# Two gated feed-forwards around a recurrent and convolution mixer, with norms

A Trainium2 kernel in Tile, and a series of changes to it. Each change is traced through the code, then its result is given.

The kernel streams weight blocks into SBUF by DMA from the sync queue. ScalarE copies each block to a float32r high part, VectorE subtracts to get the low part, and TensorE accumulates high-high, low-high and high-low products in eight PSUM banks. In each feed-forward the first column block uses the unnormalised transposed activations `xT`; the other ten gate and up blocks go two at a time through `seven`, which forms a two-by-two block product of units 0 and 1 from seven products and adds units 2 and 3 with `usual`. `normalise` builds `units` by scaling the plain copies `vs` in place with `norm.bc`, and `sums` prepares the combined operands in `sf`. The mixer between the feed-forwards spreads its elementwise work through `defer` and `pump`. Tile derives all waits from the traced reads and writes, and gives slots of the tags `big` (10), `keep` (13) and `ps` (8) at each tile's first write.

## The inputs

The reference program's inputs, by name, type and shape:

~~~text
x: float32 [1, 256, 2048]
ffn1_norm: float32 [1, 2048]
ffn1_w_gate: float32 [1, 2048, 5632]
ffn1_w_up: float32 [1, 2048, 5632]
ffn1_w_down: float32 [1, 5632, 2048]
mix_norm: float32 [1, 2048]
w_in: float32 [1, 2048, 5120]
lru_conv_w: float32 [1, 4, 1024]
lru_conv_b: float32 [1, 1024]
lru_w_a: float32 [1, 8, 128, 128]
lru_b_a: float32 [1, 8, 128]
lru_w_i: float32 [1, 8, 128, 128]
lru_b_i: float32 [1, 8, 128]
lru_lambda: float32 [1, 1024]
sc_conv_w: float32 [1, 3, 1024]
lru_out_norm: float32 [1, 1024]
sc_out_norm: float32 [1, 1024]
w_out: float32 [1, 2048, 2048]
ffn2_norm: float32 [1, 2048]
ffn2_w_gate: float32 [1, 2048, 5632]
ffn2_w_up: float32 [1, 2048, 5632]
ffn2_w_down: float32 [1, 5632, 2048]
final_norm: float32 [2048]
~~~

## The kernel

This version passes the check below.

~~~python
import math
from collections import deque
from contextlib import ExitStack
import concourse.bass as bass
import concourse.tile as tile
from concourse import mybir
from concourse._compat import with_exitstack
from concourse.masks import make_identity
F32 = mybir.dt.float32
F32R = mybir.dt.float32r
AF = mybir.ActivationFunctionType
ALU = mybir.AluOpType
AX = mybir.AxisListType
P = 128
D = 2048
S = 256
FF = 5632
NT = S // P
KD = D // P
KF = FF // P
CW = 512
NC_D = D // CW
UK = 4
NH = 8
EPS = 1e-6
SQRT_FLOOR = 2.0**-114
class Engine:
    pinned = False
    def __init__(self, tc, engine):
        self.tc, self.engine = tc, engine
    def __getattr__(self, name):
        def call(*args, **kwargs):
            ins = getattr(self.engine, name)(*args, **kwargs)
            return self.tc.keep_in_program_order(ins) if Engine.pinned else ins
        return call
@with_exitstack
def hybrid_block(ctx: ExitStack, tc: tile.TileContext, a: dict, out: bass.AP):
    nc = tc.nc
    Engine.pinned = False
    dve, act, pe = (Engine(tc, e) for e in (nc.vector, nc.scalar, nc.tensor))
    x = a["x"][0]
    out = out[0]
    pending = deque()
    owed = [0.0]
    def defer(cost, fn):
        pending.append((cost, fn))
    def flush():
        while pending:
            pending.popleft()[1]()
    def pump(budget):
        owed[0] = min(owed[0], 0.0) + budget
        while pending and owed[0] > 0:
            cost, fn = pending.popleft()
            fn()
            owed[0] -= cost
    const = ctx.enter_context(tc.tile_pool(name="const", bufs=1))
    splits = ctx.enter_context(tc.tile_pool(name="splits", bufs=2))
    bigs = ctx.enter_context(tc.tile_pool(name="bigs", bufs=10))
    stream = ctx.enter_context(tc.tile_pool(name="stream", bufs=1, side="right"))
    raws = ctx.enter_context(tc.tile_pool(name="raws", bufs=3, side="right"))
    work = ctx.enter_context(tc.tile_pool(name="work", bufs=2, side="right"))
    psum = ctx.enter_context(tc.tile_pool(name="psum", bufs=8, space=bass.MemoryType.PSUM))
    def bank(name):
        return psum.tile([P, 512], F32, tag="ps", name=name)
    def f32(ap):
        return ap.bitcast(F32)
    xres = stream.tile([P, NT, D], F32, name="xres")
    def load_x(c):
        cs = slice(c * CW, (c + 1) * CW)
        nc.sync.dma_start(xres[:, :, cs], x[:, cs].rearrange("(t p) d -> p t d", p=P))
    ident = const.tile([P, P], F32, name="ident")
    make_identity(nc, ident)
    ones = const.tile([P, P], F32, name="ones")
    dve.memset(ones, 1.0)
    vec = {}
    def load_vectors(group, name, engine):
        n = sum(g[2] for g in group)
        rows = const.tile([n, P], F32, name=f"rows_{name}")
        cols = const.tile([P, n], F32, name=f"cols_{name}")
        at = 0
        for key, ap, k in group:
            engine.dma_start(rows[at : at + k, :], ap.rearrange("(r p) -> r p", p=P))
            vec[key] = cols[:, at : at + k]
            at += k
        def turn():
            pv = bank(f"pv_{name}")
            pe.transpose(pv[:, :n], rows, ident[:n, :n])
            dve.tensor_copy(cols, pv[:, :n])
        return turn
    first_turn = load_vectors([("ffn1_norm", a["ffn1_norm"][0], 16)], "first", nc.sync)
    load_x(0)
    first_turn()
    turns = [
        load_vectors(
            [
                ("mix_norm", a["mix_norm"][0], 16),
                ("ffn2_norm", a["ffn2_norm"][0], 16),
                ("lru_lambda", a["lru_lambda"][0], 8),
                ("lru_conv_b", a["lru_conv_b"][0], 8),
                ("lru_b_a", a["lru_b_a"][0].rearrange("h d -> (h d)"), 8),
                ("lru_b_i", a["lru_b_i"][0].rearrange("h d -> (h d)"), 8),
                ("lru_out_norm", a["lru_out_norm"][0], 8),
                ("sc_out_norm", a["sc_out_norm"][0], 8),
            ],
            "many",
            nc.gpsimd,
        ),
        load_vectors(
            [
                ("lru_conv_w", a["lru_conv_w"][0].rearrange("k d -> (k d)"), 32),
                ("sc_conv_w", a["sc_conv_w"][0].rearrange("k d -> (k d)"), 24),
            ],
            "conv",
            nc.gpsimd,
        ),
    ]
    def big(name):
        return bigs.tile([P, UK, 2 * S], F32R, tag="big", name=name)
    extra = []
    turn_of = {"raw": 0, "split": 0, "hold": False}
    def load(src, name, pieces=((0, UK),), loaded=None, kept=False):
        if kept is None and extra and not turn_of["hold"]:
            turn_of["raw"] += 1
            kept = turn_of["raw"] % 5 > 2
        if kept:
            raw = extra[1].tile([P, UK, CW], F32, tag="kept", name=f"raw_{name}", bufs=2)
        else:
            raw = raws.tile([P, UK, CW], F32, tag="raw", name=f"raw_{name}")
        for i, e in pieces:
            nc.sync.dma_start(raw[:, i:e, :], src[i * P : e * P].rearrange("(j p) c -> p j c", p=P))
            if loaded:
                loaded(i)
        return raw
    def parts_of(raw, name, pieces=((0, 2), (2, UK)), split=None):
        pool, bufs = splits, 2
        if extra:
            turn_of["split"] += 1
            if turn_of["split"] % 3 == 0:
                pool, bufs = extra[0], 1
        hi = pool.tile([P, UK, CW], F32R, tag="hi", name=f"hi_{name}", bufs=bufs)
        lo = pool.tile([P, UK, CW], F32R, tag="lo", name=f"lo_{name}", bufs=bufs)
        for i, e in pieces:
            if split:
                split(i)
            act.copy(hi[:, i:e, :], raw[:, i:e, :])
            if split:
                dve.tensor_tensor(lo[:, i:e, :], raw[:, i:e, :], f32(hi[:, i:e, :]), op=ALU.subtract)
        if not split:
            dve.tensor_tensor(lo, raw, f32(hi), op=ALU.subtract)
        return [(hi[:, j, :], lo[:, j, :]) for j in range(UK)]
    def unit(src, name):
        return parts_of(load(src, name, kept=None), name)
    def stationary(tile, t):
        return [(tile[:, j, t * P : (t + 1) * P], tile[:, j, S + t * P : S + (t + 1) * P]) for j in range(UK)]
    def multiply(targets, blk, apart=False):
        more = dict(skip_group_check=True) if apart else {}
        for ps, st, begin, _ in targets:
            for j in range(UK):
                pe.matmul(ps, st[j][0], blk[j][0], start=begin and j == 0, stop=False, **more)
                pe.matmul(ps, st[j][1], blk[j][0], start=False, stop=False, **more)
        for ps, st, _, end in targets:
            for j in range(UK):
                pe.matmul(ps, st[j][0], blk[j][1], start=False, stop=end and j == UK - 1, **more)
    class Norm:
        def __init__(self, name, gain):
            self.name, self.gain = name, gain
            self.xT = [None] * (KD // UK)
            self.ss = work.tile([P, NT, NC_D], F32, tag="ss", name=f"ss_{name}")
        def squares(self, c, engine=None):
            for t in range(NT):
                x, part = xres[:, t, c * CW : (c + 1) * CW], self.ss[:, t, c : c + 1]
                if engine is dve:
                    junk = work.tile([P, CW], F32, tag="junkv", name=f"junkv_{self.name}_{c}_{t}", bufs=1)
                    dve.scalar_tensor_tensor(junk, x, 1.0, x, op0=ALU.mult, op1=ALU.mult, accum_out=part)
                else:
                    junk = work.tile([P, CW], F32, tag="junk", name=f"junk_{self.name}_{c}_{t}", bufs=1)
                    act.activation(junk, x, AF.Square, accum_out=part)
        def turn(self, ks, plain=None):
            for k in ks:
                pt = bank(f"pt_{self.name}_{k}")[:, :S]
                for t in range(NT):
                    pe.transpose(pt[:, t * P : (t + 1) * P], xres[:, t, k * P : (k + 1) * P], ident)
                g = self.gain[:, k : k + 1]
                if k % UK == 0:
                    self.xT[k // UK] = big(f"xT_{self.name}_{k // UK}")
                xT = self.xT[k // UK][:, k % UK, :]
                hi, lo = xT[:, :S], xT[:, S:]
                act.activation(hi, pt, AF.Copy, scale=g)
                if plain:
                    for t in range(NT):
                        act.activation(plain[t][:, k % UK, :], pt[:, t * P : (t + 1) * P], AF.Copy, scale=g)
                dve.scalar_tensor_tensor(lo, pt, g, f32(hi), op0=ALU.mult, op1=ALU.subtract)
        def later(self, c):
            defer(1.6, lambda: self.turn(range(4 * c, 4 * c + 4)))
            defer(0.1, lambda: self.squares(c))
        def factor(self):
            tot = work.tile([P, NT], F32, tag="tot", name=f"tot_{self.name}")
            dve.reduce_sum(tot, self.ss, axis=AX.X)
            self.r = inv_sqrt(tot, D, self.name)
        def rows(self):
            pb = bank(f"pb_{self.name}")
            for t in range(NT):
                dg = work.tile([P, P], F32, tag="diag", name=f"diag_{self.name}_{t}")
                dve.tensor_scalar(dg, ident, self.r[:, t : t + 1], None, op0=ALU.mult)
                pe.matmul(pb[:, t * P : (t + 1) * P], ones, dg, start=True, stop=True)
            self.bc = work.tile([P, S], F32, tag="bc", name=f"bc_{self.name}")
            dve.tensor_copy(self.bc, pb[:, :S])
    def inv_sqrt(tot, n, name, w=NT):
        def t(tag):
            return work.tile([P, w], F32, tag=f"{tag}{w}", name=f"{tag}_{name}")
        v, s, y, q, r = (t(tag) for tag in "vsyqr")
        dve.tensor_scalar(v, tot, 1.0 / n, EPS, op0=ALU.mult, op1=ALU.add)
        act.activation(s, v, AF.Sqrt)
        dve.reciprocal(y, s)
        dve.scalar_tensor_tensor(q, y, -0.5, y, op0=ALU.mult, op1=ALU.mult)
        dve.tensor_tensor(q, q, v, op=ALU.mult)
        dve.scalar_tensor_tensor(r, q, 1.5, y, op0=ALU.add, op1=ALU.mult)
        return r
    def columns(w, c0, xT, name):
        ps = [bank(f"ps_{name}_{f}") for f in range(4)]
        for u in range(KD // UK):
            blk = unit(w[u * UK * P : (u + 1) * UK * P, c0 : c0 + CW], f"{name}_{u}")
            for part in range(2):
                for j in range(UK):
                    x = xT[u][:, j, :]
                    for f in range(4):
                        wf = blk[j][part][:, f * P : (f + 1) * P]
                        if part == 0:
                            pe.matmul(ps[f], wf, x, start=u == 0 and j == 0, stop=False)
                        else:
                            end = u == KD // UK - 1 and j == UK - 1
                            pe.matmul(ps[f][:, :S], wf, x[:, :S], start=False, stop=end)
            pump(1.5)
        return ps
    def product(w, c, us, y, name, stagger=False, between=None):
        ps = [bank(f"ps_{name}_{t}") for t in range(NT)]
        cs = slice(c * CW, (c + 1) * CW)
        late = []
        for i, u in enumerate(us):
            blk = unit(w[u * UK * P : (u + 1) * UK * P, cs], f"{name}_{u}")
            begin, end = i == 0, i == len(us) - 1
            if stagger and i >= len(us) - 2:
                late.append((u, blk, begin, end))
            else:
                multiply([(ps[t], stationary(y(u), t), begin, end) for t in range(NT)], blk)
            if between:
                between(i)
            pump(1.5)
        for t in range(NT):
            for u, blk, begin, end in late:
                multiply([(ps[t], stationary(y(u), t), begin, end)], blk)
        return ps
    def seven_of(sf, x0, x1, v, spare, parts):
        a11, a12, a21, a22 = v[0, 0], v[0, 1], v[1, 0], v[1, 1]
        parts = iter(parts)
        def split(i, q):
            hi, lo = next(parts)
            act.copy(hi, q)
            dve.tensor_tensor(lo, q, f32(hi), op=ALU.subtract)
            sf[i] = [(hi[:, j, :], lo[:, j, :]) for j in range(UK)]
        sf.update({0: stationary(x0, 0), 1: stationary(x1, 0), 3: stationary(x1, 1)})
        dve.tensor_tensor(spare, a21, a22, op=ALU.add)
        split(4, spare)
        def rest():
            dve.tensor_tensor(a21, a11, a21, op=ALU.subtract)
            dve.tensor_tensor(a11, spare, a11, op=ALU.subtract)
            split(5, a11)
            split(6, a21)
            dve.tensor_tensor(a12, a12, a11, op=ALU.subtract)
            split(2, a12)
        return rest
    def quad(tile):
        return tile.rearrange("p (j c) -> p j c", j=UK)
    def seven(w, rows, cols, sf, xs, name, keep, done, between=None):
        a, c, e, d = (bank(f"ps_{name}_{n}") for n in "aced")
        def get(u, n, kept=False):
            src = w[u * UK * P : (u + 1) * UK * P, cols[n] : cols[n] + CW]
            return load(src, f"{name}_{u}{n}", kept=kept)
        (r0, r1), two = rows, len(xs) > 1
        w11, w12 = get(r0, 0, True), get(r0, 1, True)
        b2, w22 = get(xs[0][0], 1), get(r1, 1)
        b3 = get(xs[1][0], 1) if two else None
        a2, w21 = get(xs[0][0], 0), get(r1, 0)
        a3 = get(xs[1][0], 0) if two else None
        def snap(ps, n):
            s = keep(f"{n}_{name}")
            act.copy(s, ps)
            return s
        def product_of(i, raw, ps, begin=False, end=True):
            multiply([(ps, sf[i], begin, end)], parts_of(raw, f"{name}_p{i}"), True)
        def usual(i, raw, n, *targets):
            blk = parts_of(raw, f"{name}_x{i}{n}")
            multiply([(ps, stationary(xs[i][1], t), b, z) for ps, t, b, z in targets], blk, True)
        product_of(0, w11, a, True)
        s1 = snap(a, "s1")
        dve.tensor_tensor(w11, w12, w11, op=ALU.subtract)
        product_of(4, w11, c, True)
        s5 = snap(c, "s5")
        if between:
            between(0)
        usual(0, b2, 1, (e, 1, True, not two), (c, 0, False, False))
        if between:
            between(1)
        dve.tensor_tensor(w11, w22, w11, op=ALU.subtract)
        product_of(5, w11, a)
        u2 = snap(a, "u2")
        if between:
            between(2)
        if two:
            usual(1, b3, 1, (e, 1, False, True), (c, 0, False, False))
        dve.tensor_tensor(w12, w22, w12, op=ALU.subtract)
        product_of(6, w12, a)
        u3 = snap(a, "u3")
        done(1, 1, e, [u3, s5])
        product_of(2, w22, c)
        done(0, 1, c, [u2])
        usual(0, a2, 0, (d, 0, True, False), (a, 1, False, False))
        dve.tensor_tensor(w11, w21, w11, op=ALU.subtract)
        product_of(3, w11, a, end=not two)
        if two:
            usual(1, a3, 0, (a, 1, False, True), (d, 0, False, False))
        done(1, 0, a, [])
        product_of(1, w21, d)
        done(0, 0, d, [s1])
    def ffn(tag, norm, after, opening=False):
        with (
            tc.tile_pool(name=f"ffn{tag}", bufs=1) as fp,
            tc.tile_pool(name=f"more{tag}", bufs=1, side="right") as mp,
        ):
            extra.extend((fp, mp))
            turn_of["hold"] = True
            wg, wu, wd = (a[f"ffn{tag}_w_{s}"][0] for s in ("gate", "up", "down"))
            def keep(name, dt=F32):
                return fp.tile([P, CW], dt, tag="keep", name=name, bufs=13)
            hidden = {}
            turned = {}
            waiting = []
            def turn_hidden(u, t, h, again):
                if u not in hidden:
                    hidden[u] = big(f"h{tag}_{u}")
                pt = bank(f"ph{tag}_{u}_{t}")
                for j in range(UK):
                    pe.transpose(pt[:, j * P : (j + 1) * P], h[:, j * P : (j + 1) * P], ident)
                pt = pt.rearrange("p (j c) -> p j c", j=UK)
                hi = hidden[u][:, :, t * P : (t + 1) * P]
                lo = hidden[u][:, :, S + t * P : S + (t + 1) * P]
                act.copy(hi, pt)
                dve.tensor_tensor(lo, pt, f32(hi), op=ALU.subtract)
                if again:
                    act.copy(quad(h), pt)
                    turned[u, t] = quad(h)
            def settle():
                while waiting:
                    turn_hidden(*waiting.pop(0))
            units, vs, sf = [], {}, {}
            def room(u):
                for t in range(NT):
                    vs[t, u] = quad(keep(f"v{tag}_{u}_{t}"))
                return {t: vs[t, u] for t in range(NT)}
            def plain(u):
                x = f32(norm.xT[u])
                for t, v in room(u).items():
                    dve.tensor_tensor(
                        v, x[:, :, t * P : (t + 1) * P], x[:, :, S + t * P : S + (t + 1) * P], op=ALU.add
                    )
            def normalise(u):
                if u == len(units):
                    units.append(big(f"x{tag}_{u}"))
                for t in range(NT):
                    hi, lo = (slice(o + t * P, o + (t + 1) * P) for o in (0, S))
                    v = vs[t, u]
                    dve.tensor_tensor(v, v, norm.bc[:, hi].unsqueeze(1).to_broadcast([P, UK, P]), op=ALU.mult)
                    act.copy(units[u][:, :, hi], v)
                    dve.tensor_tensor(units[u][:, :, lo], v, f32(units[u][:, :, hi]), op=ALU.subtract)
            def sums():
                if not left:
                    pair = [big(f"xs{tag}_{i}") for i in range(2)]
                    halves = [(b[:, :, o : o + P], b[:, :, o + P : o + S]) for b in pair for o in (0, S)]
                    left.append(seven_of(sf, units[0], units[1], vs, quad(keep(f"spare{tag}")), halves))
                else:
                    left.pop()()
            left = []
            if opening:
                follow = {
                    (1, "g"): [norm.rows, lambda: plain(0)],
                    (1, "u"): [flush, lambda: normalise(0), lambda: plain(1)],
                    (2, "g"): [lambda: normalise(1), sums],
                    (2, "u"): [lambda: normalise(2), sums],
                    (3, "g"): [lambda: normalise(3)],
                }
            else:
                follow = {
                    (0, "g"): [flush],
                    (0, "u"): [norm.factor, lambda: plain(0)],
                    (1, "g"): [norm.rows, lambda: plain(1), lambda: normalise(0)],
                    (1, "u"): [lambda: normalise(1), sums, lambda: plain(2)],
                    (2, "g"): [lambda: normalise(2), lambda: plain(3)],
                }
            ps = {(m, t): bank(f"ps_{m}{tag}_0_{t}") for m in "gu" for t in range(NT)}
            Engine.pinned = opening
            for u in range(KD // UK):
                for m, w in (("g", wg), ("u", wu)):
                    n = f"{m}{tag}_0_{u}"
                    src = w[u * UK * P : (u + 1) * UK * P, :CW]
                    if opening and (u, m) == (0, "g"):
                        pieces = ((0, 1), (1, 2), (2, 4))
                        raw = load(src, n, pieces, lambda i: load_x(1) if i == 1 else None)
                        blk = parts_of(raw, n, pieces, lambda i: norm.turn((i,) if i < 2 else (2, 3)))
                        for j in range(UK):
                            for t in range(NT):
                                yh, yl = stationary(norm.xT[u], t)[j]
                                pe.matmul(ps[m, t], yh, blk[j][0], start=j == 0, stop=False)
                                pe.matmul(ps[m, t], yl, blk[j][0], start=False, stop=False)
                                pe.matmul(ps[m, t], yh, blk[j][1], start=False, stop=False)
                        continue
                    raw = load(src, n)
                    if opening and (u, m) == (0, "u"):
                        load_x(2)
                        load_x(3)
                    if opening and (u, m) == (0, "u"):
                        norm.squares(0, dve)
                    blk = parts_of(raw, n, ((0, 2), (2, 4)), (lambda i: None) if opening else None)
                    if opening and u < 3 and m == ("u" if u < 2 else "g"):
                        norm.turn(range(4 * u + 4, 4 * u + 8), room(u + 1) if u else None)
                        if u == 0:
                            norm.squares(1)
                            norm.squares(2, dve)
                            norm.squares(3, dve)
                            norm.factor()
                    multiply([(ps[m, t], stationary(norm.xT[u], t), u == 0, u == 3) for t in range(NT)], blk)
                    pump(1.5)
                    if (u, m) == (1, "u"):
                        Engine.pinned = False
                    for fn in follow.get((u, m), ()):
                        fn()
            if not opening:
                units.append(big(f"x{tag}_3"))
            xs = list(enumerate(units))[2:]
            for t in range(NT):
                sg = keep(f"sg{tag}_0_{t}")
                act.activation(sg, ps["g", t], AF.Silu, scale=norm.r[:, t : t + 1])
                dve.scalar_tensor_tensor(sg, ps["u", t], norm.r[:, t : t + 1], sg, op0=ALU.mult, op1=ALU.mult)
                waiting.append((0, t, sg, False))
            turn_of["hold"] = False
            def down(last):
                us = sorted(set(hidden) | {w[0] for w in waiting})
                m, n = us[-2:]
                def update(c, t, *parts):
                    xr = xres[:, t, c * CW : (c + 1) * CW]
                    for p in parts:
                        dve.scalar_tensor_tensor(xr, p, 0.5, xr, op0=ALU.mult, op1=ALU.add)
                    if last:
                        after(c, t)
                for c in (0, 3):
                    end = last and tag == 2 and c == NC_D - 1
                    ps = product(
                        wd, c, us[:-2] + [n, m], hidden.get, f"d{tag}_{m}_{c}", end,
                        (lambda i: settle()) if c == 0 else None,
                    )
                    Engine.pinned = end
                    for t in range(NT):
                        update(c, t, ps[t])
                    if c == 0:
                        sh = {}
                        seven_of(
                            sh, hidden[m], hidden[n],
                            {(t, i): turned[u, t] for t in range(NT) for i, u in ((0, m), (1, n))},
                            quad(keep(f"hspare{tag}_{m}")),
                            [[quad(keep(f"hs{tag}_{m}_{i}_{z}", F32R)) for z in range(2)] for i in range(4)],
                        )()
                        got = {}
                        def add(t, b, ps, tiles):
                            got[t, b] = [ps] + tiles
                            if (0, b) in got and (1, b) in got:
                                for i in range(NT):
                                    update(2 - b, i, *got[i, b])
                        if tag == 1 and m == 5:
                            prepare()
                        seven(wd, (m, n), (2 * CW, CW), sh, [(u, hidden[u]) for u in us[:-2]], f"d{tag}_{m}", keep, add)
                hidden.clear()
                turned.clear()
            for s in range(5):
                cs = (CW + 2 * s * CW, 2 * CW + 2 * s * CW)
                sg = {}
                def total(ps, tiles):
                    for p in tiles[1:]:
                        dve.tensor_tensor(tiles[0], tiles[0], p, op=ALU.add)
                    if not tiles:
                        return ps
                    dve.tensor_tensor(tiles[0], ps, tiles[0], op=ALU.add)
                    return tiles[0]
                def gate(t, n, ps, tiles):
                    g = total(ps, tiles)
                    sg[t, n] = tiles[0] if tiles else keep(f"z{tag}_{s}")
                    act.activation(sg[t, n], g, AF.Silu)
                def up(t, n, ps, tiles):
                    dve.tensor_tensor(sg[t, n], total(ps, tiles), sg[t, n], op=ALU.mult)
                    if (t, n) == (1, 0):
                        settle()
                    waiting.append((1 + 2 * s + n, t, sg[t, n], s % 2 == 0))
                def meanwhile(i):
                    if i == 1:
                        settle()
                    elif s == 0 and not opening:
                        (sums, lambda: normalise(3))[i // 2]()
                seven(wg, (0, 1), cs, sf, xs, f"g{tag}_{s}", keep, gate, meanwhile)
                seven(wu, (0, 1), cs, sf, xs, f"u{tag}_{s}", keep, up)
                if s % 2 == 0:
                    down(s == 4)
            extra.clear()
    def small(name):
        return const.tile([P, NH], F32, name=name)
    sp2, hba, hbi = small("sp2"), small("hba"), small("hbi")
    def prepare():
        for t in turns:
            t()
        lam = vec["lru_lambda"]
        m, e, den, sr, s2, pl = (small(f"lam_{n}") for n in ("abs", "exp", "den", "s", "s2", "poly"))
        act.activation(m, lam, AF.Abs)
        act.activation(e, m, AF.Exp, scale=-1.0)
        dve.tensor_scalar(den, e, 2.0, None, op0=ALU.add)
        dve.reciprocal(den, den)
        dve.tensor_tensor(sr, e, den, op=ALU.mult)
        dve.tensor_tensor(s2, sr, sr, op=ALU.mult)
        dve.tensor_scalar(pl, s2, 2.0 / 17, None, op0=ALU.mult)
        for d in (15, 13, 11, 9, 7, 5, 3):
            dve.scalar_tensor_tensor(pl, pl, 2.0 / d, s2, op0=ALU.add, op1=ALU.mult)
        dve.scalar_tensor_tensor(pl, pl, 2.0, sr, op0=ALU.add, op1=ALU.mult)
        dve.tensor_scalar(sp2, lam, -2.0, 0.0, op0=ALU.mult, op1=ALU.max)
        dve.scalar_tensor_tensor(sp2, pl, 2.0, sp2, op0=ALU.mult, op1=ALU.add)
        dve.tensor_scalar(hba, vec["lru_b_a"], 0.5, None, op0=ALU.mult)
        dve.tensor_scalar(hbi, vec["lru_b_i"], 0.5, None, op0=ALU.mult)
    n1 = Norm("n1", vec["ffn1_norm"])
    held = {}
    def to_mixer(c, t):
        if t == 0:
            if c == 0:
                held["nm"] = Norm("nm", vec["mix_norm"])
        else:
            held["nm"].later(c)
    ffn(1, n1, to_mixer, True)
    nm = held["nm"]
    with tc.tile_pool(name="mixer", bufs=1) as mp, tc.tile_pool(name="mixw", bufs=2) as mw:
        wgate = {}
        def gate_weights(key, src):
            raw = raws.tile([P, NH, P], F32, tag="raw", name=f"rawgate_{key}")
            nc.sync.dma_start(raw, src.rearrange("h i j -> i h j"))
            both = bigs.tile([P, 2, NH, P], F32R, tag="big", name=f"gate_{key}")
            hi, lo = both[:, 0], both[:, 1]
            act.copy(hi, raw)
            dve.tensor_tensor(lo, raw, f32(hi), op=ALU.subtract)
            wgate[key] = (hi, lo)
        yT = []
        acc = mp.tile([P, 2, S], F32, name="acc")
        bc2 = mp.tile([P, S], F32, name="bc2")
        w_in = a["w_in"][0]
        cw, scw = vec["lru_conv_w"], vec["sc_conv_w"]
        zx, gv, hs, vs, ds, ts, cc, ys, xcs = ({} for _ in range(9))
        def tmp(tag, name, w=S, dt=F32, bufs=2):
            return mw.tile([P, w], dt, tag=tag, name=f"{tag}_{name}", bufs=bufs)
        def halves(ps, name):
            b = tmp("half", name, bufs=4)
            act.copy(b, ps[:, S:])
            return b
        def conv_lru(q):
            z = zx.pop(q)
            xc = tmp("xc", q, bufs=3)
            act.activation(
                xc, z[:, :S], AF.Identity, scale=cw[:, q : q + 1], bias=vec["lru_conv_b"][:, q : q + 1]
            )
            for kk in range(1, 4):
                w1 = cw[:, 8 * kk + q : 8 * kk + q + 1]
                dve.scalar_tensor_tensor(xc, z[:, kk : kk + S], w1, xc, op0=ALU.mult, op1=ALU.add)
            xcs[q] = xc
        def gates(q):
            xc = xcs.pop(q)
            xs = tmp("xs", q, 2 * S, F32R)
            act.copy(xs[:, :S], xc)
            dve.tensor_tensor(xs[:, S:], xc, f32(xs[:, :S]), op=ALU.subtract)
            th = {}
            for g, hb in (("a", hba), ("i", hbi)):
                hi, lo = wgate[g]
                pg = bank(f"pgate_{g}_{q}")
                pe.matmul(pg[:, :S], hi[:, q, :], xs[:, :S], start=True, stop=False)
                pe.matmul(pg[:, :S], hi[:, q, :], xs[:, S:], start=False, stop=False)
                pe.matmul(pg[:, :S], lo[:, q, :], xs[:, :S], start=False, stop=True)
                th[g] = tmp(f"th{g}", q, bufs=1)
                act.activation(th[g], pg[:, :S], AF.Tanh, bias=hb[:, q : q + 1], scale=0.5)
            T = hs[q]
            sp = sp2[:, q : q + 1]
            act.activation(T, th["a"], AF.Tanh, bias=sp, scale=sp)
            v = vs[q // 4][:, (q % 4) * S : (q % 4 + 1) * S]
            dve.scalar_tensor_tensor(v, th["i"], 1.0, xc, op0=ALU.add, op1=ALU.mult)
        def roots(half):
            T = ts[half]
            d = tmp("d", half, 4 * S, bufs=1)
            dve.tensor_scalar(d, T, 1.0, None, op0=ALU.add)
            dve.tensor_scalar(T, T, SQRT_FLOOR, None, op0=ALU.max)
            act.activation(T, T, AF.Sqrt)
            ds[half] = d
        def inverse(q):
            d = ds[q // 4][:, (q % 4) * S : (q % 4 + 1) * S]
            dve.reciprocal(d, d)
        def drive(half):
            T, v, d = ts[half], vs[half], ds[half]
            dve.tensor_tensor(v, v, d, op=ALU.mult)
            dve.tensor_tensor(v, v, T, op=ALU.mult)
            dve.tensor_scalar(d, d, 2.0, -1.0, op0=ALU.mult, op1=ALU.add)
        def scan(q):
            o = slice((q % 4) * S, (q % 4 + 1) * S)
            d, v = ds[q // 4][:, o], vs[q // 4][:, o]
            dve.tensor_tensor_scan(hs[q], d, v, 0.0, op0=ALU.mult, op1=ALU.add)
        def finish(y, k, gain, grp, first):
            sq = tmp("ysq", k)
            act.activation(sq, y, AF.Square)
            ac = acc[:, grp, :]
            if first:
                dve.tensor_copy(ac, sq)
            else:
                dve.tensor_tensor(ac, ac, sq, op=ALU.add)
            hi, lo = yT[k // UK][:, k % UK, :S], yT[k // UK][:, k % UK, S:]
            act.activation(hi, y, AF.Copy, scale=gain)
            dve.scalar_tensor_tensor(lo, y, gain, f32(hi), op0=ALU.mult, op1=ALU.subtract)
        def gelu(q):
            g = gv.pop(q)
            g2 = tmp("g2", q)
            act.activation(g2, g, AF.Square)
            act.activation(g2, g2, AF.Copy, scale=0.044715, bias=1.0)
            dve.tensor_tensor(g2, g2, g, op=ALU.mult)
            act.activation(g2, g2, AF.Tanh, scale=math.sqrt(2.0 / math.pi))
            dve.scalar_tensor_tensor(g2, g2, 1.0, g, op0=ALU.add, op1=ALU.mult)
            dve.scalar_tensor_tensor(g2, g2, 0.5, hs.pop(q), op0=ALU.mult, op1=ALU.mult)
            finish(g2, q, vec["lru_out_norm"][:, q : q + 1], 0, q == 0)
        def conv_short(q):
            z = cc.pop(q)
            dve.tensor_tensor(z[:, 2:], z[:, 2:], bc2, op=ALU.mult)
            y = tmp("y", q, bufs=8)
            act.activation(y, z[:, :S], AF.Copy, scale=scw[:, q : q + 1])
            for kk in range(1, 3):
                w1 = scw[:, 8 * kk + q : 8 * kk + q + 1]
                dve.scalar_tensor_tensor(y, z[:, kk : kk + S], w1, y, op0=ALU.mult, op1=ALU.add)
            dve.tensor_tensor(y, y, bc, op=ALU.mult)
            ys[q] = y
        def lru_x(ps, half):
            qs = range(4 * half, 4 * half + 4)
            for f, q in enumerate(qs):
                z = tmp("zx", q, S + 3, bufs=4)
                nc.gpsimd.memset(z[:, :3], 0.0)
                b = halves(ps[f], f"x{q}")
                dve.tensor_tensor(b, ps[f][:, :S], b, op=ALU.add)
                dve.tensor_tensor(z[:, 3:], b, bc, op=ALU.mult)
                zx[q] = z
            ts[half] = tmp("T", half, 4 * S)
            vs[half] = tmp("v", half, 4 * S, bufs=1)
            for q in qs:
                hs[q] = ts[half][:, (q % 4) * S : (q % 4 + 1) * S]
                defer(1.2, lambda q=q: conv_lru(q))
                defer(0.8, lambda q=q: gates(q))
            defer(1.2, lambda: roots(half))
            for q in qs:
                defer(1.7, lambda q=q: inverse(q))
            defer(2.8, lambda: drive(half))
            for q in qs:
                defer(0.6, lambda q=q: scan(q))
        def lru_gate(ps, half):
            for f in range(4):
                q = 4 * half + f
                g = tmp("g", q, bufs=4)
                b = halves(ps[f], f"g{q}")
                dve.tensor_tensor(g, ps[f][:, :S], b, op=ALU.add)
                dve.tensor_tensor(g, g, bc, op=ALU.mult)
                gv[q] = g
                defer(1.9, lambda q=q: gelu(q))
        def sc_c(ps, half):
            for f in range(4):
                q = 4 * half + f
                c = tmp("cc", q, S + 2, bufs=5)
                nc.gpsimd.memset(c[:, :2], 0.0)
                act.copy(c[:, 2:], ps[f][:, S:])
                dve.tensor_tensor(c[:, 2:], ps[f][:, :S], c[:, 2:], op=ALU.add)
                cc[q] = c
        def sc_x(ps, half):
            for f in range(4):
                q = 4 * half + f
                c = cc[q][:, 2:]
                b = halves(ps[f], f"sx{q}")
                dve.tensor_tensor(b, ps[f][:, :S], b, op=ALU.add)
                dve.tensor_tensor(c, b, c, op=ALU.mult)
                defer(1.5, lambda q=q: conv_short(q))
        def sc_b(ps, half):
            if any(4 * half + f not in ys for f in range(4)):
                flush()
            for f in range(4):
                q = 4 * half + f
                y = ys.pop(q)
                b = halves(ps[f], f"b{q}")
                dve.tensor_tensor(b, ps[f][:, :S], b, op=ALU.add)
                dve.tensor_tensor(y, b, y, op=ALU.mult)
                defer(0.8, lambda q=q, y=y: finish(y, NH + q, vec["sc_out_norm"][:, q : q + 1], 1, q == 0))
        order = [
            (lru_x, 0, 0), (lru_x, 0, 1), (sc_c, 3, 0), (lru_gate, 1, 0), (sc_x, 4, 0),
            (lru_gate, 1, 1), (sc_c, 3, 1), (sc_x, 4, 1), (sc_b, 2, 0), (sc_b, 2, 1),
        ]
        for i, (use, part, half) in enumerate(order):
            ps = columns(w_in, part * (D // 2) + half * CW, nm.xT, f"in_{part}_{half}")
            if i == 0:
                flush()
                nm.factor()
                nm.rows()
                bc = nm.bc
                dve.tensor_tensor(bc2, bc, bc, op=ALU.mult)
                gate_weights("a", a["lru_w_a"][0])
                gate_weights("i", a["lru_w_i"][0])
                yT += [big(f"yT_{u}") for u in range(KD // UK)]
            use(ps, half)
        n2 = Norm("n2", vec["ffn2_norm"])
        w_out = a["w_out"][0]
        rs = []
        for c in range(NC_D):
            cs = slice(c * CW, (c + 1) * CW)
            for g in range(2):
                if c == 0 and g == 1:
                    flush()
                ps = product(w_out, c, (2 * g, 2 * g + 1), yT.__getitem__, f"o{c}_{g}")
                if c == 0:
                    pst = bank(f"pst_{g}")
                    for t in range(NT):
                        pe.matmul(
                            pst[:, t : t + 1], acc[:, g, t * P : (t + 1) * P], ones[:, :1], start=True, stop=True
                        )
                    tot = work.tile([P, NT], F32, tag="tot", name=f"tot_y{g}")
                    dve.tensor_copy(tot, pst[:, :NT])
                    rs.append(inv_sqrt(tot, D // 2, f"y{g}"))
                for t in range(NT):
                    xr = xres[:, t, cs]
                    dve.scalar_tensor_tensor(xr, ps[t], rs[g][:, t : t + 1], xr, op0=ALU.mult, op1=ALU.add)
            n2.later(c)
    fss = const.tile([P, NT, NC_D], F32, name="fss")
    ov = out.rearrange("(t p) d -> p t d", p=P)
    def last(c, t):
        if c == 0 and t == 0:
            held["fin"] = bigs.tile([P, D], F32, tag="big", name="fin")
            nc.scalar.dma_start(held["fin"], a["final_norm"].partition_broadcast(P))
        fin = held["fin"]
        cs = slice(c * CW, (c + 1) * CW)
        xr = xres[:, t, cs]
        part = fss[:, t, c : c + 1]
        junk = work.tile([P, CW], F32, tag="junk", name=f"junk_f_{c}_{t}", bufs=1)
        act.activation(junk, xr, AF.Square, accum_out=part)
        def single(tag):
            return work.tile([P, 1], F32, tag=tag, name=f"{tag}_{t}")
        if c < NC_D - 1:
            dve.scalar_tensor_tensor(xr, xr, -0.5, fin[:, cs], op0=ALU.mult, op1=ALU.mult)
            if c == NC_D - 2:
                pre = held[t] = single("pre")
                dve.reduce_sum(pre, fss[:, t, : c + 1], axis=AX.X)
                dve.tensor_scalar(pre, pre, 1.0 / D, EPS, op0=ALU.mult, op1=ALU.add)
                if t == 0:
                    lastgain = fin[:, D - CW :]
                    dve.tensor_scalar(lastgain, lastgain, -0.5, None, op0=ALU.mult)
                act.activation(single("root"), pre, AF.Sqrt)
            return
        v, y, q, r = (single(f"f{n}") for n in "vyqr")
        act.activation(y, part, AF.Sqrt, bias=held[t], scale=1.0 / D)
        dve.reciprocal(y, y)
        dve.scalar_tensor_tensor(v, part, 1.0 / D, held[t], op0=ALU.mult, op1=ALU.add)
        dve.scalar_tensor_tensor(q, v, y, y, op0=ALU.mult, op1=ALU.mult)
        dve.scalar_tensor_tensor(r, q, -3.0, y, op0=ALU.add, op1=ALU.mult)
        for engine, begin, end in ((act, 0, 256), (dve, 1536, 2048), (act, 256, 768), (dve, 768, 1536)):
            o = slice(begin, end)
            xo = xres[:, t, o]
            if begin == D - CW:
                dve.scalar_tensor_tensor(xo, xo, r, fin[:, o], op0=ALU.mult, op1=ALU.mult)
            elif engine is act:
                act.activation(xo, xo, AF.Copy, scale=r)
            else:
                dve.tensor_scalar(xo, xo, r, None, op0=ALU.mult)
            nc.sync.dma_start(ov[:, t, o], xo)
    ffn(2, n2, last)
_INS = [
    "x", "ffn1_norm", "ffn1_w_gate", "ffn1_w_up", "ffn1_w_down", "mix_norm", "w_in",
    "lru_conv_w", "lru_conv_b", "lru_w_a", "lru_b_a", "lru_w_i", "lru_b_i", "lru_lambda",
    "sc_conv_w", "lru_out_norm", "sc_out_norm", "w_out",
    "ffn2_norm", "ffn2_w_gate", "ffn2_w_up", "ffn2_w_down", "final_norm",
]
def kernel(**inputs):
    import numpy as _np
    import concourse.bacc as _bacc
    import concourse.tile as _tile
    from concourse import mybir as _mybir
    from concourse.bass_utils import run_bass_kernel_spmd as _run
    nc = _bacc.Bacc("TRN2", target_bir_lowering=False, num_devices=1, dynamic_dma_scratch_size=2048)
    arrays, args = {}, {}
    for name in _INS:
        v = _np.ascontiguousarray(inputs[name])
        arrays[f"in_{name}_dram"] = v
        args[name] = nc.dram_tensor(
            f"in_{name}_dram", v.shape, _mybir.dt.from_np(v.dtype), kind="ExternalInput"
        ).ap()
    o = nc.dram_tensor("out_0_dram", (1, S, D), F32, kind="ExternalOutput").ap()
    with _tile.TileContext(nc) as tc:
        hybrid_block(tc, args, o)
    r = _run(nc, [arrays], core_ids=[0])
    return r.results[0]["out_0_dram"]
~~~

## The check

Each version is built for the chip and then run in the instruction-level simulator with its race detector on. The run must end, and the outputs must be finite and agree with the reference within bounds. A version can fail by a data race (a PSUM bank conflict among them), a semaphore race, a deadlock, NaN or inf, wrong values, a read of memory that it has not written, or a refusal by the build. The simulator fills memory that was never written with NaN and refuses most reads of bytes that still belong to an earlier tile. Tile gives a tile its slot at its first write; tiles of one tag take their slots in the order in which the code first writes them, while other ready work may be reordered; a deadlock over slots is found when the kernel is built.

## Change 1, to the kernel above

~~~diff
--- before.py
+++ after.py
@@ -386,7 +386,6 @@
                     (1, "u"): [flush, lambda: normalise(0), lambda: plain(1)],
                     (2, "g"): [lambda: normalise(1), sums],
                     (2, "u"): [lambda: normalise(2), sums],
-                    (3, "g"): [lambda: normalise(3)],
                 }
             else:
                 follow = {
@@ -433,8 +432,7 @@
                         Engine.pinned = False
                     for fn in follow.get((u, m), ()):
                         fn()
-            if not opening:
-                units.append(big(f"x{tag}_3"))
+            units.append(big(f"x{tag}_3"))
             xs = list(enumerate(units))[2:]
             for t in range(NT):
                 sg = keep(f"sg{tag}_0_{t}")
@@ -501,7 +499,7 @@
                 def meanwhile(i):
                     if i == 1:
                         settle()
-                    elif s == 0 and not opening:
+                    elif s == 0 and (i or not opening):
                         (sums, lambda: normalise(3))[i // 2]()
                 seven(wg, (0, 1), cs, sf, xs, f"g{tag}_{s}", keep, gate, meanwhile)
                 seven(wu, (0, 1), cs, sf, xs, f"u{tag}_{s}", keep, up)
~~~

In the opening feed-forward the change moves `normalise(3)` from after step `(3, "g")` into the `meanwhile` hook of the first gate `seven`, and appends the `x{tag}_3` tile to `units` beforehand. Two things are to be checked: whether `units[3]` is fully written before `usual(1, b3, ...)` reads it, and whether the `big` and `keep` slots suffice with `vs[t, 3]` live into `seven`.

After the loop `units` holds three tiles, so the append puts `x1_3` at index 3 and `xs` is units 2 and 3. In the first gate `seven`, `between(2)` calls `normalise(3)`; `len(units)` is 4, so it writes that same tile. Its two `t` passes fill columns 0 to 255 with high parts and 256 to 511 with low parts for all four `j`. `usual(1, b3, ...)` is traced after `between(2)`, so its matmuls depend on those writes. `between(0)` does nothing in the opening, where `i or not opening` is false for `i` 0; the second `sums` already ran at `(2, "u")`.

For `keep`, eight `v` tiles, `spare`, two `sg`, `s1` and `s5` make 13. The fourteenth, `u2`, comes before `normalise(3)`, but `normalise(2)` and the second `sums` at `(2, "u")` have ended the use of the `v` tiles of units 0 to 2 and of `spare`, seven slots. For `big`, four `xT`, three units and two `xs` tiles make nine, and `h1_0` is the tenth. `x1_3` takes the slot of an `xT`, whose readers all stand in the earlier loop.

Verdict: it passes the check.

Result: the version passed the check.

## Change 2, on top of change 1

~~~diff
--- before.py
+++ after.py
@@ -432,7 +432,8 @@
                         Engine.pinned = False
                     for fn in follow.get((u, m), ()):
                         fn()
-            units.append(big(f"x{tag}_3"))
+            if not opening:
+                units.append(big(f"x{tag}_3"))
             xs = list(enumerate(units))[2:]
             for t in range(NT):
                 sg = keep(f"sg{tag}_0_{t}")
~~~

The change makes the append of `x{tag}_3` to `units` conditional on `not opening`, so in the opening feed-forward `normalise(3)` inside `meanwhile` creates that tile. Two things are to be checked: whether `xs` holds units 2 and 3 when `seven` evaluates `two`, and whether `normalise(3)` writes `units[3]` before any matmul that must read it.

In the opening the `follow` lists call `normalise(0)`, `normalise(1)` and `normalise(2)`, so `units` has three tiles when the loop ends. The append is skipped there. `xs = list(enumerate(units))[2:]` then makes a new list with one entry, unit 2. Inside `seven`, `two = len(xs) > 1` is false: `b3` and `a3` are `None`, both `usual(1, ...)` calls are skipped, and `usual(0, b2, 1, (e, 1, True, not two), ...)` closes bank `e` after unit 2.

`normalise(3)` does run, in `meanwhile(2)`. It finds `len(units)` equal to 3, appends a tile to `units` and fills it. `xs` is a separate list built earlier, so that tile does not enter it, and the same one-entry `xs` is passed to all five gate and five up calls.

The products cover rows 0 to 1023 through units 0 and 1, and rows 1024 to 1535 through unit 2. Rows 1536 to 2047, 512 of 2048, are missing from ten of the eleven hidden blocks, so the values are wrong.

Verdict: it gives wrong values.

Result: the version gave wrong values.

~~~text
output 0 (1, 256, 2048): relative error 1.108e+00 (under 2e-2 is asked for); farthest at (0, 8, 1530): 59.125633239746094 for -59.90771484375
~~~

## Change 3, on top of change 1

~~~diff
--- before.py
+++ after.py
@@ -212,9 +212,10 @@
         dve.tensor_scalar(v, tot, 1.0 / n, EPS, op0=ALU.mult, op1=ALU.add)
         act.activation(s, v, AF.Sqrt)
         dve.reciprocal(y, s)
-        dve.scalar_tensor_tensor(q, y, -0.5, y, op0=ALU.mult, op1=ALU.mult)
+        dve.tensor_tensor(q, y, y, op=ALU.mult)
         dve.tensor_tensor(q, q, v, op=ALU.mult)
-        dve.scalar_tensor_tensor(r, q, 1.5, y, op0=ALU.add, op1=ALU.mult)
+        dve.tensor_scalar(q, q, -0.5, 1.5, op0=ALU.mult, op1=ALU.add)
+        dve.tensor_tensor(r, y, q, op=ALU.mult)
         return r
     def columns(w, c0, xT, name):
         ps = [bank(f"ps_{name}_{f}") for f in range(4)]
@@ -382,10 +383,11 @@
             left = []
             if opening:
                 follow = {
-                    (1, "g"): [norm.rows, lambda: plain(0)],
-                    (1, "u"): [flush, lambda: normalise(0), lambda: plain(1)],
-                    (2, "g"): [lambda: normalise(1), sums],
-                    (2, "u"): [lambda: normalise(2), sums],
+                    (0, "u"): [lambda: plain(0)],
+                    (1, "u"): [flush, lambda: plain(1)],
+                    (2, "g"): [norm.rows, lambda: normalise(0)],
+                    (2, "u"): [lambda: normalise(1), sums],
+                    (3, "g"): [lambda: normalise(2)],
                 }
             else:
                 follow = {
@@ -413,19 +415,16 @@
                                 pe.matmul(ps[m, t], yh, blk[j][1], start=False, stop=False)
                         continue
                     raw = load(src, n)
-                    if opening and (u, m) == (0, "u"):
-                        load_x(2)
-                        load_x(3)
-                    if opening and (u, m) == (0, "u"):
-                        norm.squares(0, dve)
+                    if opening and u < 2 and m == "u":
+                        load_x(u + 2)
                     blk = parts_of(raw, n, ((0, 2), (2, 4)), (lambda i: None) if opening else None)
                     if opening and u < 3 and m == ("u" if u < 2 else "g"):
+                        if u == 2:
+                            norm.squares(3)
+                            norm.factor()
                         norm.turn(range(4 * u + 4, 4 * u + 8), room(u + 1) if u else None)
-                        if u == 0:
-                            norm.squares(1)
-                            norm.squares(2, dve)
-                            norm.squares(3, dve)
-                            norm.factor()
+                        for c in ((0, 1), (2,), ())[u]:
+                            norm.squares(c)
                     multiply([(ps[m, t], stationary(norm.xT[u], t), u == 0, u == 3) for t in range(NT)], blk)
                     pump(1.5)
                     if (u, m) == (1, "u"):
@@ -499,7 +498,7 @@
                 def meanwhile(i):
                     if i == 1:
                         settle()
-                    elif s == 0 and (i or not opening):
+                    elif s == 0:
                         (sums, lambda: normalise(3))[i // 2]()
                 seven(wg, (0, 1), cs, sf, xs, f"g{tag}_{s}", keep, gate, meanwhile)
                 seven(wu, (0, 1), cs, sf, xs, f"u{tag}_{s}", keep, up)
~~~

The change respells the Newton step of `inv_sqrt` and, in the opening feed-forward, moves the `load_x`, `squares`, `factor`, `rows`, `plain`, `normalise` and `sums` calls to later or different steps. Two things are to be checked: whether all of `ss` is written before `norm.factor` reduces it, and whether the second `sums` call writes `sf[5]`, `sf[6]` and `sf[2]` before `seven` reads them, with enough `keep` slots.

`norm.squares(c)` runs for `c` 0 and 1 at `(0, "u")` and for 2 at `(1, "u")`; `norm.squares(3)` stands at `(2, "g")` directly before `norm.factor()`. Each call writes two columns of `ss`, so all eight are written before `reduce_sum`. `load_x(2)` at `(0, "u")` and `load_x(3)` at `(1, "u")` precede the squares and turns of their columns. `norm.rows` follows `factor` and precedes `normalise(0)`. The Newton step still gives `y * (1.5 - 0.5 * v * y * y)`.

The first `sums`, at `(2, "u")`, comes after units 0 and 1 are normalised and sets `sf[0]`, `sf[1]`, `sf[3]` and `sf[4]`. `seven` uses entries 0 and 4, then `between(0)` runs `rest`, which sets 5, 6 and 2. `product_of` looks up `sf[i]` when called, and its calls for 5, 6 and 2 come later.

Eight `v` tiles, `spare`, two `sg`, `s1` and `s5` fill the 13 `keep` slots. Before `u2`, `normalise(2)` and `rest` have freed seven, and `rest` writes its splits to `big` tiles, of which nine have then been started.

Verdict: it passes the check.

Result: the version passed the check.
